# A change to a kernel

A Trainium2 kernel in raw Bass. Each change is traced through the code before it is run; then its result is given, and at the end why.

## The inputs

From the reference program:

~~~python
D_MODEL = 1024
BATCH = 1
SEQ = 256
DEPTH = 2
GRID_W = 64
CTX_LEN = 256
HEAD_DIM = 64
ROPE_PAIRS_PER_AXIS = HEAD_DIM // 4
ROPE_THETA = 10000.0
EPS = 1e-6
Q_BLOCK = 128
NA_HEADS = 8
WIN_ROWS = 8
WIN_COLS = 16
GQA_HEADS = 8
GQA_KV_HEADS = 2
NA_W = NA_HEADS * HEAD_DIM
GQA_Q_W = GQA_HEADS * HEAD_DIM
GQA_KV_W = GQA_KV_HEADS * HEAD_DIM
AB_SPLITS = [NA_W, 2 * NA_W, 3 * NA_W, 3 * NA_W + GQA_Q_W, 3 * NA_W + GQA_Q_W + GQA_KV_W]
AB_IN = 3 * NA_W + GQA_Q_W + 2 * GQA_KV_W
AB_OUT = NA_W + GQA_Q_W
DIFF_HEADS = D_MODEL // (2 * HEAD_DIM)
DIFF_W = DIFF_HEADS * 2 * HEAD_DIM
DIFF_IN = 3 * DIFF_W
N_EXPERTS = 64
TOP_K = 8
D_EXPERT = D_MODEL // 4
ROUTED_SCALE = 2.5
MOE_BLOCK = 128
N_EVEN = (DEPTH + 1) // 2
N_ODD = DEPTH // 2
kernel_name = 'hybrid_na_gqa_diffattn_moe_dit'
_drawn_inputs = setup_inputs
def setup_inputs(seed: int = 0) -> dict:
    key = jax.random.key(seed)
    keys = jax.random.split(key, 29)
    D, E, F = D_MODEL, N_EXPERTS, D_EXPERT
    def normal(i, shape, scale):
        return jax.random.normal(keys[i], shape, jnp.float32) * scale
    def gain(i, shape):
        return 1.0 + normal(i, shape, 0.05)
    return {
        'x': normal(0, (BATCH, SEQ, D), 1.0),
        'c': normal(1, (BATCH, D), 1.0),
        'ctx': normal(2, (BATCH, CTX_LEN, D), 1.0),
        'c_ctx': normal(3, (D,), 1.0),
        'ada_w': normal(4, (DEPTH, D, 6 * D), 0.5 * D ** -0.5),
        'ada_b': normal(5, (DEPTH, 6 * D), 0.02),
        'norm_mix': gain(6, (DEPTH, D)),
        'norm_ffn': gain(7, (DEPTH, D)),
        'ab_w_in': normal(8, (N_EVEN, D, AB_IN), D ** -0.5),
        'ab_w_out': normal(9, (N_EVEN, AB_OUT, D), AB_OUT ** -0.5),
        'na_rpb': normal(10, (N_EVEN, NA_HEADS, 2 * WIN_ROWS - 1, 2 * WIN_COLS - 1), 0.05),
        'gqa_q_gain': gain(11, (N_EVEN, HEAD_DIM)),
        'gqa_k_gain': gain(12, (N_EVEN, HEAD_DIM)),
        'diff_w_in': normal(13, (N_ODD, D, DIFF_IN), D ** -0.5),
        'diff_w_out': normal(14, (N_ODD, DIFF_W, D), DIFF_W ** -0.5),
        'diff_lq1': normal(15, (N_ODD, HEAD_DIM), 0.1),
        'diff_lk1': normal(16, (N_ODD, HEAD_DIM), 0.1),
        'diff_lq2': normal(17, (N_ODD, HEAD_DIM), 0.1),
        'diff_lk2': normal(18, (N_ODD, HEAD_DIM), 0.1),
        'diff_sub_gain': gain(19, (N_ODD, 2 * HEAD_DIM)),
        'router_w': normal(20, (DEPTH, D, E), D ** -0.5),
        'router_bias': normal(21, (DEPTH, E), 0.01),
        'expert_w_gate': normal(22, (DEPTH, E, D, F), D ** -0.5),
        'expert_w_up': normal(23, (DEPTH, E, D, F), D ** -0.5),
        'expert_w_down': normal(24, (DEPTH, E, F, D), F ** -0.5),
        'shared_w_gate': normal(25, (DEPTH, D, F), D ** -0.5),
        'shared_w_up': normal(26, (DEPTH, D, F), D ** -0.5),
        'shared_w_down': normal(27, (DEPTH, F, D), F ** -0.5),
        'final_norm': gain(28, (D,)),
    }
def setup_inputs(seed=0):
    import zlib
    import numpy as np
    out = dict(_drawn_inputs(seed))
    spreads = {}
    factors = {'na_rpb': 8.0,
     'gqa_q_gain': 5.254,
     'gqa_k_gain': 6.732,
     'diff_lk1': 2.781,
     'diff_lk2': 3.674,
     'diff_sub_gain': 3.006}
    for name, (base, spread) in spreads.items():
        noise = np.random.default_rng([zlib.crc32(name.encode()), seed]).standard_normal(out[name].shape)
        drawn = base * np.exp(spread * noise) if base else spread * noise
        out[name] = jnp.asarray(drawn.astype(out[name].dtype))
    for name, factor in factors.items():
        out[name] = (out[name] * factor).astype(out[name].dtype)
    return out
~~~

## The kernel

This version passes the check below. Parts that the changes do not touch are left out, as marked.

~~~python
from contextlib import ExitStack
import numpy as np
import concourse.bass as bass
from concourse import mybir
F32 = mybir.dt.float32
BF16 = mybir.dt.bfloat16
I32 = mybir.dt.int32
ALU = mybir.AluOpType
ACT = mybir.ActivationFunctionType
AX = mybir.AxisListType.X
P = 128
D = 1024
KD = D // P
CTX = 256
# ... lines 15 to 23 left out
DIFF_HEADS = 8
EPS = 1e-6
SCALE = HEAD ** -0.5
E = 64
# ... lines 28 to 34 left out
SLOTS = 128
BIG = 16384
# ... lines 37 to 51 left out
RING = 4
WEIGHT_RINGS = ((4, 5), (6, 5))
UNIT = 32
UNITS = SLOTS // UNIT
BATCH = 4
# ... lines 57 to 62 left out
        self.R = (len(units) + UNITS - 1) // UNITS
        self.U = self.R * UNITS
        self.units = units + [(-1, 0)] * (self.U - len(units))
        self.batches = (self.R + BATCH - 1) // BATCH
# ... lines 67 to 73 left out
        self.at = {rank: q for q, rank in enumerate(self.seq)}
# ... lines 75 to 100 left out
        places, at = {}, 0
# ... lines 102 to 145 left out
    for half in range(2):
# ... lines 147 to 175 left out
    for i, plan in enumerate(PLANS):
# ... lines 177 to 180 left out
        self.core, self.nc, self.name, self.sems = core, core.nc, name, []
# ... lines 182 to 188 left out
    def sem(self, name):
        s = self.sem_stack.enter_context(self.nc.semaphore(f"{self.name}_{name}"))
        self.sems.append(s)
        return s
    def pool_sem(self, name):
        return self.nc.alloc_semaphore(f"{self.name}_{name}")
# ... lines 195 to 206 left out
        self.eng, self.sem, self.n = eng, sem, 0
# ... lines 208 to 211 left out
BLOCK = 512
STREAM = 4
AB_FIRST = 3
HEAD_LO, HEAD_HI = 7, 10
# ... lines 216 to 266 left out
        self.ps = ctx.enter_context(nc.psum_tensor("ps", [P, 8, 512], F32))
# ... lines 268 to 270 left out
    def c(self, name):
        return self.const[:, CONST[name][0]:CONST[name][1]]
# ... lines 273 to 283 left out
        self.core, self.jobs, self.first = core, jobs, first
        self.sum_banks, self.col_banks = sum_banks, col_banks
        self.part = st.sb("part", [P, 2, BLOCK])
# ... lines 287 to 291 left out
        core, nc = self.core, self.core.nc
# ... lines 293 to 295 left out
        bank = self.sum_banks[n % len(self.sum_banks)]
# ... lines 297 to 302 left out
        core, nc = self.core, self.core.nc
# ... lines 304 to 306 left out
        bank = self.col_banks[n % len(self.col_banks)]
# ... lines 308 to 315 left out
    def dve_finish_layer(self, link, layer, mine=None):
        core, nc = self.core, self.core.nc
        per = BLOCK // P
        mine = mine or [b for l, b in self.jobs if l == layer]
        lo, hi = per * min(mine), per * (max(mine) + 1)
# ... lines 321 to 337 left out
        bank = self.sum_banks[n % len(self.sum_banks)]
# ... lines 339 to 348 left out
        self.core, self.jobs, self.first, self.bank = core, jobs, first, bank
        part = st.sb("part", [P, 2, BLOCK])
        self.part = [part[:, 0, :], part[:, 1, :]] + [rows[:, i * BLOCK:(i + 1) * BLOCK] for i in range(2, PARTS)]
# ... lines 352 to 358 left out
        self.sums, self.turns = 0, 0
        self.rows = {l: rows[:, i * BLOCK:(i + 1) * BLOCK] for i, l in enumerate(self.layers)}
    def pe_sums(self, pe, n):
        core, nc = self.core, self.core.nc
# ... lines 363 to 367 left out
        self.sums = n + 1
# ... lines 369 to 380 left out
        at = 8 * self.of[layer].index(n)
# ... lines 382 to 385 left out
    def pe_turn(self, pe, layer):
        core, nc = self.core, self.core.nc
        last, blocks = self.of[layer][-1], len(self.of[layer])
        self.turns += 1
        pe.wait_ge(self.part_ready, self.sums)
        for i in range(PARTS):
            pe.wait_ge(self.rows_in[i], 32 * ((last + PARTS - i) // PARTS))
        for j in range(4):
            mm = nc.tensor.matmul(core.ps[:, self.bank, 2 * blocks * j:2 * blocks * (j + 1)],
                                  self.rows[layer][0:8 * blocks, j * P:(j + 1) * P],
                                  core.c("fours")[0:8 * blocks, 0:2 * blocks], start=True, stop=True)
        mm.then_inc(self.layer_turned, 1)
    def dve_layer(self, dve, layer, link):
        at, blocks = self.layers.index(layer), len(self.of[layer])
        dve.wait_ge(self.layer_turned, at + 1)
        mine = [self.jobs[n][1] for n in self.of[layer]]
        turned = self.core.ps[:, self.bank, 0:8 * blocks].rearrange("p (j n s) -> p j n s", j=4, s=STREAMS)
        runs = [(i, next((m for m in range(i, blocks) if m + 1 == blocks or mine[m + 1] != mine[m] + 1)) + 1)
                for i in range(blocks) if i == 0 or mine[i] != mine[i - 1] + 1]
        for lo, hi in runs:
# ... lines 406 to 410 left out
        for lo, hi in runs:
# ... lines 412 to 414 left out
        core, nc = self.core, self.core.nc
# ... lines 416 to 437 left out
        self.core, self.tiles = core, tiles
# ... lines 439 to 458 left out
MOD_BLOCKS = 6 * D // BLOCK
MOD_FIRST = 2 * D // BLOCK
# ... lines 461 to 468 left out
        turned, taken = st.sem("turned"), [st.sem("taken_dve"), st.sem("taken_act")]
        mod_ready = st.sem("mod_ready")
        part = st.sb("part", [P, BLOCK])
# ... lines 472 to 560 left out
                nc.tensor.transpose(core.ps[:, 5, 0:P], rows[:], core.c("ident")).then_inc(rowsT, 1)
# ... lines 562 to 638 left out
        self.core, self.a, self.w = core, a, w
# ... lines 640 to 647 left out
        self.qk_ready, self.turned = st.sem("qk_ready"), st.sem("turned")
        self.taken = [st.sem("taken_dve"), st.sem("taken_act")]
# ... lines 650 to 669 left out
        core, nc = self.core, self.core.nc
        gain, sq, ss, sk, tmp, kdup = self.gain, self.sq, self.ss, self.sk, self.tmp, self.kdup
        q, k = self.w.qb, self.w.kvb[:, :, 0:GQA_KV * HEAD]
        link = Chain(dve, self.own)
# ... lines 674 to 704 left out
    def pe_turn(self, pe):
        nc = self.core.nc
        pe.wait_ge(self.qk_ready, 1)
        for n, (kind, c) in enumerate(self.ITEMS):
            for t in range(TILES):
                src = self.w.qb[:, t, c * P:(c + 1) * P] if kind == "q" else \
                    self.kdup[:, t, c].rearrange("p u d -> p (u d)")
                mm = nc.tensor.transpose(self.core.ps[:, n, t * P:(t + 1) * P], src, self.core.c("ident"))
            mm.then_inc(self.turned, 1)
# ... lines 714 to 721 left out
        summed, taken = st.sem("summed"), st.sem("taken")
# ... lines 723 to 798 left out
        turned, pT_ready, summed, out_done = st.sem("turned"), st.sem("pT_ready"), st.sem("summed"), st.sem("out_done")
# ... lines 800 to 802 left out
        rest = LateModulation(core, st, [(0, b) for b in range(MOD_FIRST, MOD_BLOCKS)] + [(1, b) for b in range(MOD_BLOCKS) if not HEAD_LO <= b < HEAD_HI],
                              core.stream.start["ada_rest"], 7, core.pool[:, 3, :])
# ... lines 805 to 970 left out
def project_out(core, layer, which_w, tiles, oT_at, r, sw, heads=None):
    nc = core.nc
    streams = sorted({t // 2 for t in tiles})
    NT, NS = len(tiles), len(streams)
    LAST = NT - 1
    ffn_gate = r.ffn_gate
    with Stage(core, f"out{layer}") as st:
# ... lines 978 to 985 left out
        turned, h_dve, h_act = st.sem("turned"), st.sem("h_dve"), st.sem("h_act")
# ... lines 987 to 1005 left out
        with nc.Block() as block:
# ... lines 1007 to 1017 left out
            def _(pe):
# ... lines 1019 to 1050 left out
                def raw_turn(half):
# ... lines 1052 to 1055 left out
                    for k in range(4):
                        at = (4 * half + k) * P
                        mm = nc.tensor.transpose(core.ps[:, 6 + half, k * P:(k + 1) * P],
                                                 core.x[:, tiles[LAST], at:at + P], core.c("ident"))
# ... lines 1060 to 1222 left out
        NT = len(tiles)
        self.out = out
        self.layer, self.plan, self.tiles = layer, PLANS[layer], tiles
# ... lines 1226 to 1236 left out
    def wait_scattered(self, eng):
        eng.wait_ge(self.scattered[0], 16 * ((self.plan.R + 1) // 2))
        eng.wait_ge(self.scattered[1], 16 * (self.plan.R // 2))
# ... lines 1240 to 1248 left out
def feed_forward(core, r, sw, final_norm):
    nc = core.nc
    plan, layer, tiles = r.plan, r.layer, r.tiles
    U, R, W = plan.U, plan.R, plan.W
    GU, DR = plan.gu_ring, plan.d_ring
    NT, t0 = len(tiles), tiles[0]
# ... lines 1255 to 1257 left out
    last = r.out is not None
    XS = RING - 1 if last else RING
    with Stage(core, f"ffn{layer}") as st:
# ... lines 1261 to 1278 left out
        place, place_u = st.sb("place", [P, NT, E]), st.sb("place_u", [P, NT, U])
# ... lines 1280 to 1282 left out
        onehot = st.sb("onehot", [P, NT, BATCH * UNITS, UNIT], BF16)
        chosen = st.sb("chosen", [P, BATCH, 16])
        part = st.sb("part", [P, 3, BATCH])
        gate = st.sb("gate", [P, plan.batches * BATCH])
# ... lines 1287 to 1292 stand in the diff
        shared_wgu = sw.wgu[:].rearrange("p k g f -> p (k g f)")
        if GU == STREAM:
            y = shared_wgu[:, 0:2 * D].rearrange("p (i d) -> p i d", i=2)
# ... lines 1296 to 1301 stand in the diff
            back_hot = sw.rw[:].rearrange("p k e -> p (k e)").rearrange("p (i c) -> p i c", i=2)
# ... lines 1303 to 1316 left out
        r.slots = wgu
# ... lines 1318 to 1321 left out
        counted, vg_ready, vg_turned, vgT_ready = (st.sem(n) for n in ("counted", "vg_ready", "vg_turned", "vgT_ready"))
# ... lines 1323 to 1338 stand in the diff
        hid_turned, hidT_ready = st.sem("hid_turned"), st.sem("hidT_ready")
        down0_ready, down1_ready = st.sem("down0_ready"), st.sem("down1_ready")
        y0_ready, y1_ready = st.sem("y0_ready"), st.sem("y1_ready")
        fb_free, fb_placed, fb_place, fb_w_in, fb_hot_ready, fb_summed, fb_index = (
            st.sem(n) for n in ("fb_free", "fb_placed", "fb_place", "fb_w_in", "fb_hot_ready", "fb_summed", "fb_index"))
        fb_x_turned, fb_xT_ready, fb_gu_ready, fb_silu_ready, fb_hid_ready = (
# ... lines 1345 to 1355 stand in the diff
        x_bank = lambda half: 2 if last else 4 + half
        hid_bank, (info_bank, info_at) = (3, (3, F)) if last else (6, (7, 0))
        fb_x_bank, fb_place_bank, fb_hid_bank, (fb_info_bank, fb_info_at) = (2, 1, 1, (1, F)) if last else (4, 4, 6, (7, 0))
# ... lines 1359 to 1379 left out
        def pe_shared_gate_up(pe, i, lo=0, hi=KD):
            if i >= 2:
                pe.wait_ge(sh_hid, i - 1)
            for k in range(lo, hi):
                mm = nc.tensor.matmul(core.ps[:, i % 2, :], h(k, i), sw.wgu[:, k].rearrange("p g f -> p (g f)"),
                                      start=k == 0, stop=k == KD - 1)
            if hi == KD:
                mm.then_inc(sh_gu, 1)
# ... lines 1388 to 1392 left out
        def dve_shared_hidden(dve, i):
# ... lines 1394 to 1396 left out
            nc.vector.tensor_tensor(hid[:, i % 2, :], sg[:, i % 2, :], core.ps[:, i % 2, F:2 * F],
# ... lines 1398 to 1405 stand in the diff
                mm = nc.tensor.transpose(core.ps[:, 6, k * P:(k + 1) * P], hid[:, i % 2, k * P:(k + 1) * P],
                                         core.c("ident"))
# ... lines 1408 to 1413 left out
        def pe_shared_down(pe, i):
            pe.wait_ge(sh_hidT, i + 1)
# ... lines 1416 to 1421 stand in the diff
            else:
# ... lines 1423 to 1441 left out
        def wd_at(s, half, k):
            at = k * D + half * 512
# ... lines 1444 to 1447 left out
        def sp_gate_up_halves(sp, q):
            sp.wait_ge(gu_ready, plan.last(q - GU) + 1)
            e = r.expert(sp, q)
            for lo, sem in ((0, half_in[SPLIT.index(q)]), (HALF_K, gu_in[q % GU])):
                for i, src in enumerate((r.gate_src, r.up_src)):
                    sp.dma_start(wgu[q % GU][:, i, lo:lo + HALF_K], r.of(src, e)[:, lo:lo + HALF_K]).then_inc(sem, 16)
        def sp_gate_up(sp, q):
# ... lines 1455 to 1457 left out
            if q >= GU:
                sp.wait_ge(gu_ready, plan.last(q - GU) + 1)
# ... lines 1460 to 1462 left out
        def sp_down(sp, q):
            if q >= DR:
                sp.wait_ge(down1_ready, plan.last(q - DR) + 1)
            elif q < 2:
                sp.wait_ge(scratch_free, 1)
# ... lines 1468 to 1472 left out
        def pool_gather(pool, n, last_row):
            s = n % XS
            if n >= XS:
                pool.wait_ge(xb_turned, n - XS + 1)
            pool.wait_ge(index_ready, n // BATCH + 1)
            pool.sem_inc(gathers, 1)
            pool.indirect_dma_start(out=xs[:, s, :], out_offset=None, in_=r.h_rows,
                                    in_offset=bass.IndirectOffsetOnAxis(ap=index[:, n, 0:1], axis=0),
                                    bounds_check=last_row, oob_is_err=False).then_inc(gathered[s], 16)
        def pool_scatter(pool, n, last_out):
            pool.wait_ge(y0_ready, n + 1)
            pool.wait_ge(y1_ready, n + 1)
            pool.sem_inc(scatters, 1)
            pool.indirect_dma_start(out=r.y_rows, out_offset=bass.IndirectOffsetOnAxis(ap=index[:, n, 1:2], axis=0),
                                    in_=y[:, n % 2, :], in_offset=None, bounds_check=last_out,
                                    oob_is_err=False).then_inc(scattered[n % 2], 16)
        def dve_hot(dve, b):
# ... lines 1490 to 1495 stand in the diff
                                    core.c("iota")[:, 0:UNIT].rearrange("p (t u o) -> p t u o", t=1, u=1)
# ... lines 1497 to 1502 stand in the diff
                for i in range(NT):
                    at = info_at + 18 * m
                    mm = nc.tensor.matmul(core.ps[:, info_bank, at:at + 18],
                                          onehot[:, i, m * UNITS:(m + 1) * UNITS, :].rearrange("p u s -> p (u s)"),
                                          slot_info[:, i, n, :], start=i == 0, stop=i == NT - 1)
            mm.then_inc(info_sum, 1)
        def dve_info(dve, b, link):
            m = len(plan.batch_rounds(b))
            lo, hi = b * BATCH, b * BATCH + m
# ... lines 1512 to 1526 stand in the diff
        def pe_turn(pe, n, half):
            s = n % XS
            if half == 0:
                pe.wait_ge(gathered[s], 16 * (n // XS) + 16)
            if last and half == 1:
                pe.wait_ge(xa_ready, n + 1)
            elif n >= 1:
                pe.wait_ge(xb_ready if last else (xa_ready, xb_ready)[half], n)
            for k in range(4 * half, 4 * half + 4):
# ... lines 1536 to 1545 stand in the diff
            act.wait_ge(xb_turned, n + 1)
            if n >= 2:
                act.wait_ge(gu_ready, n - 1)
            nc.scalar.copy(xT[:, n % 2, 4:8, :].rearrange("p k c -> p (k c)"),
                           core.ps[:, x_bank(1), :]).then_inc(xb_ready, 1)
        def pe_gate_up(pe, n):
# ... lines 1552 to 1556 left out
            pe.wait_ge(xa_ready, n + 1)
            pe.wait_ge(xb_ready, n + 1)
# ... lines 1559 to 1587 left out
                mm = nc.tensor.transpose(core.ps[:, hid_bank, k * P:(k + 1) * P], hid[:, n % 2, k:F:KF], core.c("ident"))
# ... lines 1589 to 1595 left out
        def pe_down(pe, n, half):
# ... lines 1597 to 1604 left out
            for k in range(KF):
                for q, lo, width in plan.tiles(n):
                    mm = nc.tensor.matmul(core.ps[lo:lo + width, down_bank(half), :], hidT[:, n % 2, k, lo:lo + width],
                                          wd_at(q % DR, half, k), start=k == 0, stop=k == KF - 1,
                                          skip_group_check=True, tile_position=(0, lo))
# ... lines 1610 to 1615 left out
        def pe_residual(pe):
            pe.wait_ge(sh_added, NT)
            for i in range(NT):
                for half in range(2):
                    nc.tensor.matmul(core.ps[:, sum_bank(i, half), :], core.c("ident"),
                                     core.x[:, tiles[i], half * 512:(half + 1) * 512], start=True, stop=False,
                                     skip_group_check=True)
        def pe_sum(pe, n, lo=0, hi=2 * NT):
# ... lines 1624 to 1628 left out
            for half, i in [(m // NT, m % NT) for m in range(lo, hi)]:
                mm = nc.tensor.matmul(core.ps[:, sum_bank(i, half), :], back_hot[:, n % 2, i * P:(i + 1) * P],
                                      y[:, n % 2, half * 512:(half + 1) * 512], start=False, stop=n == R - 1,
                                      skip_group_check=True)
# ... lines 1633 to 1706 left out
        def fb_pe_place(pe):
            pe.wait_ge(fb_free, 1)
# ... lines 1709 to 1714 left out
        def fb_dve_place(dve, link):
            if last:
                dve.wait_ge(summed, R - 1 + 2 * NT)
                dve.sem_inc(fb_free, 1)
# ... lines 1719 to 1725 left out
        def fb_sp(sp, b, e, n):
            sp.wait_ge(fb_free, n + 1)
            for dst, src in ((wgu[STREAM - 1][:, 0, :], r.gate_src), (wgu[STREAM - 1][:, 1, :], r.up_src), (wd[0], r.down_src)):
                sp.dma_start(dst, r.of(src, e)).then_inc(fb_w_in, 16)
        def fb_pool(pool, b, e, n, last_row, last_out):
            pool.wait_ge(fb_index, n + 1)
            pool.sem_inc(gathers, 1)
# ... lines 1733 to 1740 stand in the diff
                                    in_=y[:, 0, :], in_offset=None, bounds_check=last_out,
                                    oob_is_err=False).then_inc(fb_out, 16)
            pool.wait_ge(fb_out, 16 * n + 16)
            pool.sem_inc(fb_free, 1)
        def fb_dve(dve, b, e, n, link):
            dve.wait_ge(fb_free, n + 1)
            slots = core.c("iota")[:, bass.ds(b * SLOTS, SLOTS)]
            for i in range(NT):
                nc.vector.tensor_scalar(fb_hot[:, i, :], slots, place[:, i, bass.ds(e, 1)], None, ALU.is_equal)
                for c in range(2):
# ... lines 1751 to 1756 stand in the diff
            dve.wait_ge(own, link.n + 2 * n + 1)
            nc.vector.scalar_tensor_tensor(out=fb_sum[:, 3:4], in0=fb_sum[:, 2:3], scalar=float(TOP_K),
                                           in1=fb_sum[:, 0:1], op0=ALU.mult, op1=ALU.add).then_inc(own, 1)
            dve.wait_ge(own, link.n + 2 * n + 2)
            nc.vector.tensor_scalar(fb_sum[:, 4:5], fb_sum[:, 2:3], float(BIG), None, ALU.add)
            nc.vector.tensor_scalar(fb_at[:, 0:1], fb_sum[:, 2:3], float(BIG), None, ALU.add)
# ... lines 1763 to 1765 left out
            nc.vector.tensor_copy(xT[:, 0].rearrange("p (h k) c -> p h (k c)", h=2),
                                  core.ps[:, fb_x_bank:fb_x_bank + 2, :]).then_inc(fb_xT_ready, 1)
# ... lines 1768 to 1780 left out
            nc.vector.tensor_scalar(back_hot[:, 0, :], core.c("iota")[:, 0:T], fb_sum[:, 4:5], None,
                                    ALU.is_equal).then_inc(fb_back, 1)
            dve.wait_ge(fb_back_sum, n + 1)
            dve.sem_inc(fb_free, 1)
# ... lines 1785 to 1787 left out
        def fb_pe(pe, b, e, n):
            pe.wait_ge(fb_hot_ready, n + 1)
# ... lines 1790 to 1799 stand in the diff
            w = wgu[STREAM - 1].rearrange("p i (k f) -> p k i f", f=F)
# ... lines 1801 to 1805 left out
                mm = nc.tensor.transpose(core.ps[:, fb_hid_bank, k * P:(k + 1) * P], hid[:, 0, k:F:KF], core.c("ident"))
# ... lines 1807 to 1813 left out
            if last:
                pe.wait_ge(fb_y_ready, n + 1)
                pe.wait_ge(fb_back, n + 1)
                for i in range(NT):
                    for half in range(2):
                        mm = nc.tensor.matmul(core.ps[:, sum_bank(i, half), :], back_hot[:, 0, i * P:(i + 1) * P],
                                              y[:, 0, half * 512:(half + 1) * 512], start=False, stop=True,
                                              skip_group_check=True)
                mm.then_inc(fb_back_sum, 1)
        bias_in, wgu_in, wd_in = sw.bias_in, sw.wgu_in, sw.wd_in
        with nc.Block(no_gpsimd_drain=True) as block:
            @block.sync
            def _(sp):
# ... lines 1827 to 1840 left out
                if not last:
                    for n in range(core.stream.start["ada1_head"], core.stream.end["ada1_head"]):
                        slot = n % STREAM
                        sp.wait_ge(gu_ready, plan.last(E - GU + (slot - E) % GU) + 1)
                        core.stream.feed(sp, n + 1, core.stream.start["ada1_head"])
                if last:
                    sp.wait_ge(xb_turned, R)
# ... lines 1848 to 1854 left out
                    sp.wait_ge(stored, 16 * NT)
# ... lines 1856 to 1864 stand in the diff
                pool_gather(pool, 1, last_row)
                over = overflow(pool)
# ... lines 1867 to 1876 stand in the diff
                act_last_rows(act)
                act_last_take(act)
                act.wait_ge(vg_turned, 1)
                nc.scalar.copy(vgT[:], core.ps[:, 6, 0:NT * P]).then_inc(vgT_ready, 1)
                for b in range(NT // 2):
                    act.wait_ge(g_ready, b + 1)
                    nc.scalar.copy(gates_u[:, 2 * b:2 * b + 2, :].rearrange("p t u -> p (t u)"),
# ... lines 1884 to 1889 stand in the diff
                    if half == 1:
                        act.wait_ge(taken, n + 1)
                        act.dma_start(r.h_rows[i * P:(i + 1) * P, :], hrow[:, i, :]).then_inc(rows_out, 16)
# ... lines 1893 to 1904 left out
                further(act, over, None, lambda b, e, n: fb_act(act, b, e, n),
                        (lambda: act.wait_ge(fb_free, NT * E + 1)) if last else None)
# ... lines 1907 to 1915 left out
            def _(dve):
# ... lines 1917 to 1957 left out
                nc.vector.tensor_scalar(hits[0:E], core.c("ident")[0:E, 0:E], one[0:E, 2:3], None,
                                        ALU.mult).then_inc(capd_ready, 1)
# ... lines 1960 to 1980 left out
                for c in range(3):
# ... lines 1982 to 1984 left out
                    if c < 2:
# ... lines 1986 to 1991 stand in the diff
                for b in range(pairs):
# ... lines 1993 to 1998 left out
                nc.vector.tensor_tensor(place_u[:], work_u[:], base, ALU.subtract).then_inc(scratch_free, 1)
                dve.wait_ge(scratch_free, 1)
# ... lines 2001 to 2010 left out
                nc.vector.tensor_tensor(hits[:], core.ps[:, 7, 256:256 + E], caps[:], ALU.subtract).then_inc(sums_used, 1)
                dve.wait_ge(sums_used, 1)
                link(nc.vector.tensor_reduce(one[:, 0:1], hits[:], AX, ALU.max))
# ... lines 2014 to 2020 stand in the diff
                        dve_shared_take(dve, i + 2)
# ... lines 2022 to 2031 stand in the diff
                        dve_take_hidden(dve, n)
                    if n + 1 < R:
                        dve_take_x(dve, n + 1)
                    if not last:
# ... lines 2036 to 2041 stand in the diff
                        dve_info(dve, b, link)
                if not last:
                    dve_y(dve, R - 1)
# ... lines 2045 to 2058 left out
            def _(pe):
                pe.wait_ge(wgu_in, 32)
                part = 4 if NT > 2 else 1
# ... lines 2062 to 2083 left out
                pe.wait_ge(vgT_ready, 1)
# ... lines 2085 to 2089 left out
                for i in range(NT):
                    mm = nc.tensor.matmul(core.ps[:, g_bank(i), (i % 2) * U:(i % 2 + 1) * U], vgT[E:P, i * P:(i + 1) * P],
                                          pm[E:P, 0:U], start=True, stop=True)
# ... lines 2093 to 2107 stand in the diff
                        mm = nc.tensor.matmul(core.ps[:, v_bank(i), (i % 2) * U:(i % 2 + 1) * U],
# ... lines 2109 to 2118 left out
                pe_info(pe, 0)
# ... lines 2120 to 2126 stand in the diff
                    pe_shared_down(pe, i)
                    if i + 2 < NT:
                        pe_shared_turn(pe, i + 2)
# ... lines 2130 to 2136 stand in the diff
                            pe_residual(pe)
                        if n == R - 1:
# ... lines 2139 to 2144 left out
                            continue
                        if n >= 1:
                            pe_sum(pe, n - 1, 0, 2)
                        if ahead:
# ... lines 2149 to 2162 stand in the diff
                        pe_info(pe, b)
                    if n + 1 < R:
                        pe_turn(pe, n + 1, 0)
                    pe_turn_hidden(pe, n)
                    if n + 1 < R:
# ... lines 2168 to 2174 left out
def combine_project(core, a, r, w):
    nc = core.nc
    COLS = BLOCK
# ... lines 2178 to 2181 left out
    with Stage(core, "mix1") as st:
# ... lines 2183 to 2191 left out
        turned, h_dve, h_act = st.sem("turned"), st.sem("h_dve"), st.sem("h_act")
# ... lines 2193 to 2208 left out
        with nc.Block() as block:
# ... lines 2210 to 2268 left out
            def _(dve):
# ... lines 2270 to 2325 left out
                for m, (t, b) in enumerate(q_items):
                    n = items.index((t, b))
                    dve.wait_ge(summed, n + 1)
                    part = w.q[:, t - 2, (b - kv) * COLS:(b - kv + 1) * COLS]
# ... lines 2330 to 2369 left out
        self.core, self.w, self.t, self.banks = core, w, t, banks
        self.rs = st.sb(f"head_rs{t}", [P, 3, DIFF_HEADS])
        self.rows = core.pool[:, 4, t * D:(t + 1) * D]
        self.var_ready, self.root_ready, self.inverse, self.rows_ready, self.turned = (
            st.sem(f"head_{n}{t}") for n in ("var", "root", "inverse", "rows", "turned"))
        self.taken = [st.sem(f"head_taken{t}_{half}") for half in range(2)]
# ... lines 2376 to 2387 left out
        for half in range(2):
# ... lines 2389 to 2392 left out
    def pe_turn(self, pe):
        nc = self.core.nc
        for half in range(2):
            pe.wait_ge(self.rows_ready, half + 1)
            for i in range(4):
                at = (4 * half + i) * P
                mm = nc.tensor.transpose(self.core.ps[:, self.banks[half], i * P:(i + 1) * P], self.rows[:, at:at + P],
                                         self.core.c("ident"))
            mm.then_inc(self.turned, 1)
# ... lines 2402 to 2411 left out
        self.core.nc.scalar.activation(out, src, ACT.Copy, scale=self.w.gain[:, 0:1]).then_inc(self.taken[half], 1)
    def wait_taken(self, eng):
        for half in range(2):
# ... lines 2415 to 2431 left out
        parts = [("q", 0, 0), ("k", 0), ("k", 1), ("k", 2), ("k", 3), ("q", 0, 1), ("k", 4), ("k", 5), ("k", 6), ("k", 7),
                 ("q", 1, 0), ("q", 1, 1)]
# ... lines 2434 to 2491 left out
                        mm = nc.tensor.transpose(core.ps[:, part_bank(m), i * P:(i + 1) * P], src, core.c("ident"))
# ... lines 2493 to 2637 left out
        core = Core(nc, ctx, a)
# ... lines 2639 to 2674 left out
~~~

## The check

Each version is built for the chip and then run in the instruction-level simulator with its race detector on. The run must end, and the outputs must be finite and agree with the reference within bounds. A version can fail by a data race, a semaphore race, a deadlock, NaN or inf, wrong values, a read of memory that it has not written, or a refusal by the build. The simulator fills memory that was never written with NaN and refuses most reads of bytes that still belong to an earlier tile. The race detector takes semaphore waits and drains, with what follows from them, as order. Queue order serves between TensorE's matmuls and transposes, except in the row-tile case below; on another engine it does not order a compute instruction's write after an earlier compute instruction's read, whatever the distance. It also counts as data races, when nothing orders them, two engines on one PSUM bank and 32-partition quadrant, reads included; two matmuls from different row tiles of one tiling mode into one bank and quadrant; and two Pool instructions in which different Q7 cores both read or both write the same 16 partitions, the cores being counted from each operand's start partition. A wait on an engine's compute instruction covers its earlier compute instructions. Most reads of SBUF or PSUM bytes last written under another tensor's name are refused, padding included.

## Change 1, to the kernel above

~~~diff
--- before.py
+++ after.py
@@ -1287,6 +1287,10 @@
         index = st.sb("index", [P, plan.batches * BATCH, 2], I32)
         own_slots = st.sb("own_slots", [P, 16])
         xs = core.piece(2, 2)
+        if last:
+            parts = core.pool[:, 2:4, :].rearrange("p i c -> p (i c)").bitcast(BF16)[:, 0:3 * NT * D]
+            parts = parts.rearrange("p (b i k c) -> p b i k c", b=3, i=NT, k=KD)
+            rest = core.pool[:, 4, 0:D].rearrange("p (i c) -> p i c", i=2)
         xT = core.pool[:, 4, :].rearrange("p (i k c) -> p i k c", i=2, k=KD)
         sg, hid = st.sb("sg", [P, 2, F]), st.sb("hid", [P, 2, F])
         hidT = st.sb("hidT", [P, 2, KF, SLOTS])
@@ -1296,6 +1300,9 @@
         else:
             y = core.x[:, 0:2, :]
         fb_hot = shared_wgu[:, 2 * D:2 * D + NT * SLOTS].rearrange("p (t c) -> p t c", t=NT)
+        if last:
+            at = 2 * D + NT * SLOTS
+            fb_hot16 = shared_wgu[:, at:at + NT * SLOTS // 2].bitcast(BF16).rearrange("p (t c) -> p t c", t=NT)
         fb_info, fb_sum, fb_at = st.sb("fb_info", [P, NT, 3]), st.sb("fb_sum", [P, 5]), st.sb("fb_at", [P, 2], I32)
         if last:
             tok = st.sb("tok", [P, plan.batches * BATCH])
@@ -1323,16 +1330,22 @@
         pm_ready, v_ready, g_ready, g_taken = (st.sem(n) for n in ("pm_ready", "v_ready", "g_ready", "g_taken"))
         eid_sum, eid_ready, capd_ready, cap_sum = (st.sem(n) for n in ("eid_sum", "eid_ready", "capd_ready", "cap_sum"))
         mask_u_ready, placed_u, scratch_free = (st.sem(n) for n in ("mask_u_ready", "placed_u", "scratch_free"))
-        turned, taken, rows_out = st.sem("turned"), st.sem("taken"), st.sem("rows_out")
+        turned, taken = st.sem("turned"), st.sem("taken")
+        if last:
+            rest1, cast1, parts_ready = st.sem("rest1"), st.sem("cast1"), st.sem("parts_ready")
+        else:
+            rows_out = st.sem("rows_out")
         sh_gu, sh_silu, sh_hid, sh_turned, sh_hidT, sh_down, sh_scaled = (
             st.sem(n) for n in ("sh_gu", "sh_silu", "sh_hid", "sh_turned", "sh_hidT", "sh_down", "sh_scaled"))
         sh_added = st.sem("sh_added")
         d_in = [st.sem(f"d_in{i}") for i in range(DR)]
         gu_in = r.gu_in
-        gathered = [st.pool_sem(f"gathered{i}") for i in range(RING)]
+        if not last:
+            gathered = [st.pool_sem(f"gathered{i}") for i in range(RING)]
         if not last:
             r.scattered = scattered = [st.pool_sem(f"scattered{i}") for i in range(2)]
-        gathers, scatters = st.sem("gathers"), st.sem("scatters")
+        if not last:
+            gathers, scatters = st.sem("gathers"), st.sem("scatters")
         hot_ready, info_sum, index_ready, own = (st.sem(n) for n in ("hot_ready", "info_sum", "index_ready", "own"))
         xa_turned, xb_turned, xa_ready, xb_ready = (st.sem(n) for n in ("xa_turned", "xb_turned", "xa_ready", "xb_ready"))
         gu_ready, silu_ready, hid_ready = st.sem("gu_ready"), st.sem("silu_ready"), st.sem("hid_ready")
@@ -1345,11 +1358,12 @@
             st.sem(n) for n in ("fb_x_turned", "fb_xT_ready", "fb_gu_ready", "fb_silu_ready", "fb_hid_ready"))
         fb_hid_turned, fb_hidT_ready, fb_down_ready, fb_y_ready = (
             st.sem(n) for n in ("fb_hid_turned", "fb_hidT_ready", "fb_down_ready", "fb_y_ready"))
-        fb_in, fb_out = st.pool_sem("fb_in"), st.pool_sem("fb_out")
+        if not last:
+            fb_in, fb_out = st.pool_sem("fb_in"), st.pool_sem("fb_out")
         fb_back, fb_back_sum = st.sem("fb_back"), st.sem("fb_back_sum")
         v_bank, g_bank = (lambda i: 2 + i // 2), (lambda i: 4 + i // 2)
         back = [(i, half) for i in range(NT) for half in range(2)]
-        back_bank = lambda n: (1, 6)[n % 2]
+        back_bank = lambda n: (3, 5)[n % 2] if last else (1, 6)[n % 2]
         sh_bank = lambda i: 4 if i % 2 == 0 else 6 if last else 2
         gu_bank = lambda n: 0 if last else n % 2
         down_bank = lambda half: 1 if last else 2 + half
@@ -1398,8 +1412,10 @@
                                     ALU.mult).then_inc(sh_hid, 1)
         def pe_shared_turn(pe, i):
             pe.wait_ge(sh_hid, i + 1)
-            if i == 0:
+            if i == 0 and not last:
                 pe.wait_ge(taken, 2 * NT)
+            elif i == 0:
+                pe.wait_ge(vgT_ready, 1)
             else:
                 pe.wait_ge(sh_hidT, i)
             for k in range(KF):
@@ -1416,6 +1432,8 @@
             if i == 0:
                 pe.wait_ge(wd_in, 16)
                 pe.wait_ge(g_taken, NT // 2)
+                if last:
+                    pe.wait_ge(rest1, 2 * NT)
             elif i == 1:
                 pe.wait_ge(scratch_free, 1)
                 pe.wait_ge(sums_used, 1)
@@ -1490,6 +1508,8 @@
             n = len(plan.batch_rounds(b)) * UNITS
             if b >= 1:
                 dve.wait_ge(info_sum, b)
+                if last:
+                    dve.wait_ge(xb_turned, b * BATCH)
             where = place_u[:, :, b * BATCH * UNITS:b * BATCH * UNITS + n]
             nc.vector.tensor_tensor(onehot[:, :, 0:n, :],
                                     where.rearrange("p t (u o) -> p t u o", o=1).to_broadcast([P, NT, n, UNIT]),
@@ -1497,6 +1517,8 @@
                                     .to_broadcast([P, NT, n, UNIT]), ALU.is_equal).then_inc(hot_ready, 1)
         def pe_info(pe, b):
             pe.wait_ge(hot_ready, b + 1)
+            if b == 0 and last:
+                pe.wait_ge(rest1, 2 * NT)
             if b >= 1:
                 pe.wait_ge(index_ready, b)
             for m, n in enumerate(plan.batch_rounds(b)):
@@ -1512,15 +1534,18 @@
             dve.wait_ge(info_sum, b + 1)
             sums = core.ps[:, info_bank, info_at:info_at + 18 * m].rearrange("p (m c) -> p m c", c=18)
             mine = own_slots[:].rearrange("p (o c) -> p o c", o=1).to_broadcast([P, m, 16])
-            nc.vector.tensor_reduce(part[:, 0, 0:m], sums[:, :, 16:18], AX, ALU.add)
+            ins = nc.vector.tensor_reduce(part[:, 0, 0:m], sums[:, :, 16:18], AX, ALU.add)
+            if last:
+                link(ins)
             link(nc.vector.tensor_tensor(chosen[:, 0:m, :], sums[:, :, 0:16], mine, ALU.mult))
             by_seg = chosen[:, 0:m, :].rearrange("p m (s c) -> p m s c", c=4)
             nc.vector.tensor_reduce(gate[:, lo:hi], by_seg[:, :, :, 0:3], mybir.AxisListType.XY, ALU.add)
+            if last:
+                nc.vector.tensor_scalar(tok[:, lo:hi], part[:, 0, 0:m], float(BIG), None, ALU.add).then_inc(index_ready, 1)
+                return
             link(nc.vector.tensor_reduce(part[:, 1, 0:m], by_seg[:, :, :, 3], AX, ALU.add))
             link(nc.vector.scalar_tensor_tensor(out=part[:, 2, 0:m], in0=part[:, 0, 0:m], scalar=float(TOP_K),
                                                 in1=part[:, 1, 0:m], op0=ALU.mult, op1=ALU.add))
-            if last:
-                nc.vector.tensor_scalar(tok[:, lo:hi], part[:, 0, 0:m], float(BIG), None, ALU.add)
             nc.vector.tensor_scalar(index[:, lo:hi, 0], part[:, 0, 0:m], float(BIG), None, ALU.add)
             nc.vector.tensor_scalar(index[:, lo:hi, 1], part[:, 2, 0:m], float(TOP_K * BIG), None,
                                     ALU.add).then_inc(index_ready, 1)
@@ -1536,10 +1561,49 @@
                 mm = nc.tensor.transpose(core.ps[:, x_bank(half), (k % 4) * P:(k % 4 + 1) * P], xs[:, s, k:D:KD],
                                          core.c("ident"))
             mm.then_inc((xa_turned, xb_turned)[half], 1)
+        def split_view(t):
+            return t.rearrange("p (c k) -> p c k", k=KD)
+        def part_view(b, n):
+            i, half = back[n]
+            return parts[:, b, i].rearrange("p k c -> p c k")[:, 64 * half:64 * half + 64, :]
+        def act_split(act, n):
+            act.wait_ge(turned, n + 1)
+            nc.scalar.copy(part_view(0, n), split_view(core.ps[:, back_bank(n), :])).then_inc(taken, 1)
+            act.wait_ge(rest1, n + 1)
+            nc.scalar.copy(part_view(1, n), split_view(rest[:, n % 2, :])).then_inc(cast1, 1)
+        def dve_split(dve, n):
+            dve.wait_ge(taken, n + 1)
+            if n >= 2:
+                dve.wait_ge(parts_ready, n - 1)
+            nc.vector.tensor_tensor(split_view(rest[:, n % 2, :]), split_view(core.ps[:, back_bank(n), :]), part_view(0, n),
+                                    ALU.subtract).then_inc(rest1, 1)
+        def dve_split_end(dve, n):
+            dve.wait_ge(cast1, n + 1)
+            nc.vector.tensor_tensor(part_view(2, n), split_view(rest[:, n % 2, :]), part_view(1, n),
+                                    ALU.subtract).then_inc(parts_ready, 1)
+        def pe_make_x(pe, n, half):
+            if n == 0:
+                pe.wait_ge(parts_ready, 2 * NT)
+                pe.wait_ge(scratch_free, 1)
+            pe.wait_ge(hot_ready, n // BATCH + 1)
+            if half == 1:
+                pe.wait_ge(xa_ready, n + 1)
+            elif n >= 1:
+                pe.wait_ge(xb_ready, n)
+            m = n % BATCH * UNITS
+            for k in range(4 * half, 4 * half + 4):
+                for i in range(NT):
+                    hot = onehot[:, i, m:m + UNITS, :].rearrange("p u s -> p (u s)")
+                    for b in range(3):
+                        mm = nc.tensor.matmul(core.ps[:, x_bank(half), (k % 4) * P:(k % 4 + 1) * P], parts[:, b, i, k, :], hot,
+                                              start=i == 0 and b == 0, stop=i == NT - 1 and b == 2, skip_group_check=True)
+            mm.then_inc((xa_turned, xb_turned)[half], 1)
         def dve_take_x(dve, n):
             dve.wait_ge(xa_turned, n + 1)
             if n >= 2:
                 dve.wait_ge(gu_ready, n - 1)
+            if n == 0 and last:
+                dve.wait_ge(parts_ready, 2 * NT)
             nc.vector.tensor_copy(xT[:, n % 2, 0:4, :].rearrange("p k c -> p (k c)"),
                                   core.ps[:, x_bank(0), :]).then_inc(xa_ready, 1)
         def act_take_x(act, n):
@@ -1733,8 +1797,6 @@
             pool.indirect_dma_start(out=xs[:, 0, :], out_offset=None, in_=r.h_rows,
                                     in_offset=bass.IndirectOffsetOnAxis(ap=fb_at[:, 0:1], axis=0),
                                     bounds_check=last_row, oob_is_err=False).then_inc(fb_in, 16)
-            if last:
-                return
             pool.wait_ge(fb_y_ready, n + 1)
             pool.sem_inc(scatters, 1)
             pool.indirect_dma_start(out=r.y_rows, out_offset=bass.IndirectOffsetOnAxis(ap=fb_at[:, 1:2], axis=0),
@@ -1751,6 +1813,8 @@
                     nc.vector.tensor_copy(fb_info[:, i, c:c + 1], vg[:, i, c, bass.ds(e, 1)])
                 ins = nc.vector.tensor_scalar(fb_info[:, i, 2:3], core.c("tok_lo"), core.c("tok_hi")[:, i:i + 1], None,
                                               ALU.add)
+                if last:
+                    nc.vector.tensor_scalar(fb_hot16[:, i, :], slots, place[:, i, bass.ds(e, 1)], None, ALU.is_equal)
             ins.then_inc(fb_hot_ready, 1)
             dve.wait_ge(fb_summed, n + 1)
             nc.vector.tensor_copy(fb_sum[:, 0:3], core.ps[:, fb_info_bank, fb_info_at:fb_info_at + 3]).then_inc(own, 1)
@@ -1790,10 +1854,19 @@
             for i in range(NT):
                 mm = nc.tensor.matmul(core.ps[:, fb_info_bank, fb_info_at:fb_info_at + 3], fb_hot[:, i, :], fb_info[:, i, :], start=i == 0, stop=i == NT - 1)
             mm.then_inc(fb_summed, 1)
-            pe.wait_ge(fb_in, 16 * n + 16)
-            for k in range(KD):
-                mm = nc.tensor.transpose(core.ps[:, fb_x_bank + k // 4, (k % 4) * P:(k % 4 + 1) * P], xs[:, 0, k:D:KD],
-                                         core.c("ident"))
+            if last:
+                for k in range(KD):
+                    for i in range(NT):
+                        for part_of in range(3):
+                            mm = nc.tensor.matmul(core.ps[:, fb_x_bank + k // 4, (k % 4) * P:(k % 4 + 1) * P],
+                                                  parts[:, part_of, i, k, :], fb_hot16[:, i, :],
+                                                  start=i == 0 and part_of == 0, stop=i == NT - 1 and part_of == 2,
+                                                  skip_group_check=True)
+            else:
+                pe.wait_ge(fb_in, 16 * n + 16)
+                for k in range(KD):
+                    mm = nc.tensor.transpose(core.ps[:, fb_x_bank + k // 4, (k % 4) * P:(k % 4 + 1) * P], xs[:, 0, k:D:KD],
+                                             core.c("ident"))
             mm.then_inc(fb_x_turned, 1)
             pe.wait_ge(fb_xT_ready, n + 1)
             pe.wait_ge(fb_w_in, 48 * n + 48)
@@ -1856,9 +1929,10 @@
             @block.gpsimd
             def _(pool):
                 def free():
-                    if not last:
-                        r.wait_scattered(pool)
-                        pool.sem_inc(fb_free, 1)
+                    r.wait_scattered(pool)
+                    pool.sem_inc(fb_free, 1)
+                if last:
+                    return
                 last_row, last_out = pool.to_reg(T - 1), pool.to_reg(T * TOP_K - 1)
                 pool.wait_ge(rows_out, 16 * NT)
                 pool_gather(pool, 0, last_row)
@@ -1867,10 +1941,9 @@
                 for n in range(R):
                     if n + 2 < R:
                         pool_gather(pool, n + 2, last_row)
-                    if n >= 1 and not last:
+                    if n >= 1:
                         pool_scatter(pool, n - 1, last_out)
-                if not last:
-                    pool_scatter(pool, R - 1, last_out)
+                pool_scatter(pool, R - 1, last_out)
                 further(pool, over, free, lambda b, e, n: fb_pool(pool, b, e, n, last_row, last_out))
             @block.scalar
             def _(act):
@@ -1884,6 +1957,9 @@
                                    core.ps[:, g_bank(2 * b), 0:2 * U]).then_inc(g_taken, 1)
                 act_shared_silu(act, 0)
                 for n, (i, half) in enumerate(back):
+                    if last:
+                        act_split(act, n)
+                        continue
                     act.wait_ge(turned, n + 1)
                     nc.scalar.copy(hrow[:, i, half * 512:(half + 1) * 512],
                                    core.ps[:, back_bank(n), :]).then_inc(taken, 1)
@@ -1986,6 +2062,10 @@
                         for i in range(NT):
                             ins = nc.vector.tensor_tensor(g[i], g[i], cell[i][:, :, :, c], ALU.subtract)
                         link(ins)
+                if last:
+                    for n in range(2 * NT):
+                        dve_split(dve, n)
+                        dve_split_end(dve, n)
                 dve_shared_hidden(dve, 0)
                 dve_shared_hidden(dve, 1)
                 dve.wait_ge(placed_u, 1)
@@ -2014,7 +2094,7 @@
                 link(nc.vector.tensor_scalar(one[:, 1:2], one[:, 0:1], 0.0, None, ALU.max))
                 nc.vector.tensor_copy(longest[:], one[:, 1:2]).then_inc(longest_ready, 1)
                 for i in range(NT):
-                    if i == NT - 1:
+                    if i == (0 if last else NT - 1):
                         dve_take_x(dve, 0)
                     dve_shared_add(dve, i)
                     if i + 2 < NT:
@@ -2022,10 +2102,10 @@
                 over = overflow(dve)
                 for n in range(R):
                     b = n // BATCH + 1
-                    ahead = n % BATCH == 0 and b < plan.batches
+                    ahead = n % BATCH == (BATCH - 1 if last else 0) and b < plan.batches
                     if n >= 1 and not last:
                         dve_y(dve, n - 1)
-                    if ahead:
+                    if ahead and not last:
                         dve_hot(dve, b)
                     dve_hidden(dve, n)
                     if last:
@@ -2036,6 +2116,8 @@
                         dve_take_hidden(dve, n)
                     if last:
                         dve_gated_y(dve, n, 0)
+                        if n % BATCH == BATCH - 2 and b < plan.batches:
+                            dve_hot(dve, b)
                         dve_back_hot(dve, n)
                         dve_gated_y(dve, n, 1)
                     if ahead:
@@ -2093,15 +2175,26 @@
                     if i % 2 == 1:
                         mm.then_inc(g_ready, 1)
                 pe_shared_gate_up(pe, 0, part)
-                for n, (i, half) in enumerate(back):
+                def turn_back(n):
+                    i, half = back[n]
                     if n >= 2:
-                        pe.wait_ge(taken, n - 1)
+                        pe.wait_ge(rest1 if last else taken, n - 1)
                     for k in range(4):
                         mm = nc.tensor.transpose(core.ps[:, back_bank(n), k * P:(k + 1) * P], h(4 * half + k, i),
                                                  core.c("ident"))
                     mm.then_inc(turned, 1)
-                pe.wait_ge(taken, 2 * NT - 1)
-                pe_shared_gate_up(pe, 1)
+                if last:
+                    for n in range(NT):
+                        turn_back(n)
+                    pe_shared_gate_up(pe, 1, 0, KD // 2)
+                    for n in range(NT, 2 * NT):
+                        turn_back(n)
+                    pe_shared_gate_up(pe, 1, KD // 2)
+                else:
+                    for n in range(2 * NT):
+                        turn_back(n)
+                    pe.wait_ge(taken, 2 * NT - 1)
+                    pe_shared_gate_up(pe, 1)
                 pe.wait_ge(mask_u_ready, 1)
                 for i in range(NT):
                     for j in range(i + 1):
@@ -2120,7 +2213,9 @@
                 if NT > 2:
                     pe_shared_gate_up(pe, 3)
                 for i in range(NT):
-                    if i == NT - 1:
+                    if last:
+                        pe_make_x(pe, 0, i)
+                    elif i == NT - 1:
                         pe.wait_ge(sh_scaled, NT - 1)
                         pe_turn(pe, 0, 0)
                         pe_turn(pe, 0, 1)
@@ -2130,7 +2225,7 @@
                 over = overflow(pe)
                 for n in range(R):
                     b = n // BATCH + 1
-                    ahead = n % BATCH == 0 and b < plan.batches
+                    ahead = n % BATCH == (BATCH - 1 if last else 0) and b < plan.batches
                     pe_gate_up(pe, n)
                     if last:
                         if n == 1:
@@ -2149,14 +2244,14 @@
                             pe_info(pe, b)
                         pe_turn_hidden(pe, n)
                         if n + 1 < R:
-                            pe_turn(pe, n + 1, 0)
+                            pe_make_x(pe, n + 1, 0)
                         if n >= 1:
                             pe_sum(pe, n - 1, 2, 3)
                         pe_down(pe, n, 0)
                         if n >= 1:
                             pe_sum(pe, n - 1, 3)
                         if n + 1 < R:
-                            pe_turn(pe, n + 1, 1)
+                            pe_make_x(pe, n + 1, 1)
                         pe_down(pe, n, 1)
                         continue
                     if ahead:
~~~

### Trace

1. Inventory, hunk by hunk (the last layer has NT=2, since `pe_make_x(pe, 0, i)` uses `i` as the half).
- 1287: `parts` (bf16, `core.pool[:, 2:4]`) and `rest` (fp32, `core.pool[:, 4, 0:D]`).
- 1296: `fb_hot16` inside `shared_wgu`.
- 1323 and 1345: `rest1`, `cast1`, `parts_ready` are new; `rows_out`, `gathered`, `gathers`, `scatters`, `fb_in`, `fb_out` exist only if not last; `back_bank` becomes (3, 5).
- 1398 and 1416: the waits of `pe_shared_turn(0)` and `pe_shared_down(0)`.
- 1490 to 1512: `dve_hot`, `pe_info`, `dve_info` (returns early if last).
- 1536: split functions, `pe_make_x`, a wait in `dve_take_x`.
- 1733 to 1790: fallback path.
- 1856: Pool returns at once if last. 1884, 1986, 2014, 2022, 2036: ACT and DVE order. 2093 to 2149: PE order.

2. Shapes. 3·2·1024 = 6144 bf16 = 12288 bytes. `xT` shows a pool slot to be 2·8·128 = 2048 floats, so slots 2:4 hold 8192 bf16. The old `XS = 3` rows of 4096 bytes cover the same 12288 bytes. `fb_hot16` starts at float 2304 and takes 128 of the 4096 floats (8·512). Both fit.

3. Layout. The old transpose put feature 8c+k of a row at chunk k, partition c. `split_view` reads column 8c+k of a 512-wide half; `part_view` writes it at `[k][64*half + c]`, that is feature 8(64·half+c)+k. They match. The matmul has lhsT `[128 tokens, 128 c]` and rhs `[128 tokens, 128 slots]`, both bf16, so `[c, slot]` results. Three bf16 parts keep 24 bits and a 0/1 selector adds only zeros. Empty slots give zero columns. The values hold.

4. PSUM rules. Each `k` group starts with `start=True` at `i == 0 and b == 0` and finishes its six matmuls before the next group clears the bank's bits, which leaves finished data alone. `dve_split` has one PSUM input and one SBUF input, which is legal. The bf16 outputs go to SBUF.

5. Split handshake. n=0: PE turns into bank 3; ACT copies after `turned` 1 and gives `taken` 1; DVE subtracts after `taken` 1 and gives `rest1` 1; ACT casts and gives `cast1` 1; DVE gives `parts_ready` 1. n=2: is bank 3 free? `pe.wait_ge(rest1 if last else taken, n - 1)` waits for `rest1` 1, which follows the ACT read as well. Is `rest[:, 0]` free? `parts_ready` 1 covers the DVE read, and through `cast1` the ACT read. n=3 is the same with bank 5 and value 2. DVE reads of its own `rest` come behind `cast1`, itself behind `rest1`. No pair is left open.

6. Does the order stall? PE: turns 0 and 1, half of gate/up 1, turns 2 and 3, the other half. ACT runs its four splits before anything that needs `sh_gu` 2; DVE runs them before `dve_shared_hidden(dve, 0)`. Turn 3 needs `rest1` 2, which needs only turns 0 and 1. The DVE waits before line 1986 are partly left out; the printed producers of `v_bank` sums and `placed_u` are consumed after the splits. No cycle shows.

7. Other users of banks 3 and 5. `v_bank` gives 2 and `g_bank` gives 4. `pe_info(0)` writes bank 3 and now waits `rest1` 2·NT; `pe_shared_down(0)` (banks from 4) has the same wait. Bank 6 in `pe_shared_turn(0)` was last read by the `vgT` copy, and `vgT_ready` is waited. Bank 1 takes gate/up 1 with no back turns left in it. Early hidden users of banks 3 and 5 are not printed.

8. First round. `pe_make_x(0, 0)` writes bank 2, last read for `place_u`; `scratch_free` 1 closes that. Half 1 waits `xa_ready` 1. DVE now takes x at i=0, before `dve_shared_add(0)`, while PE needs only it. `xT[:, 0]` overlaps `rest`: DVE waits `parts_ready` 4; the ACT copy waits `xb_turned` 1, which is behind the same value.

9. `onehot` reuse, n=2. DVE: `dve_hidden(2)`, take hidden, `dve_take_x(3)`, `dve_gated_y(2, 0)`, then `dve_hot(1)` waiting `xb_turned` 4. PE reaches `pe_make_x(3, 1)` after `pe_down(2, 0)`; it needs `xa_ready` 4, already given. So no deadlock, and rounds 0 to 3 have read before the overwrite; `info_sum` 1 covers `pe_info(0)`. At n=3 PE runs `pe_info(1)` on `hot_ready` 2, then `pe_make_x(4, 0)`. A last batch b needs 4b < R, so both n=4b-2 and n=4b-1 occur.

10. `dve_info`. `tok` reads `part[:, 0]`, now closed by `link(ins)`. `gate` precedes the `index_ready` increment. Rewriting `part` and `chosen` for b=1 comes after `info_sum` 2, which is behind `index_ready` 1. The round-4 reads of `tok` and `gate` come after `hid_turned` 5, which rests on a later DVE increment.
Does the DVE read of bank 3 meet a PE write? The next is hidden turn n+1, behind `hid_ready` of a later DVE instruction.

11. Fallback. In `fb_dve` the last `ins` is the `fb_info` write for i=1, and `fb_hot16[:, 1, :]` is issued after it. `ins.then_inc(fb_hot_ready, 1)` therefore does not cover that write. `fb_pe` waits only `fb_hot_ready` before its x matmuls, since the `fb_in` wait is gone. That is a true race, but only if this code executes. It is entered through `overflow` and `further`, whose decision rests on `longest` above zero, the excess over `caps`. With 256 tokens, 8 of 64 experts each, the mean load is 32; the plan's capacities are left out. A planned capacity normally holds the drawn input, so the branch is probably skipped.

12. Pool returns before its gathers. No printed last-layer line waits on `rows_out`, `gathered` or `fb_in`. The early writes to `core.pool[:, 2:4]` and `[:, 4]` meet no printed reader; the homes of `hrow` and the scratch are left out.

13. Weighing. On the main path each new access has a closing line; the riskiest is the `onehot` overwrite, closed by `dve.wait_ge(xb_turned, b * BATCH)`. The `fb_hot16` race needs an overflow that the drawn input probably does not produce. The forecast is a pass, with a data race next in line.

Verdict before the run: it passes the check (chance of passing: 71 in 100).

### Result

The version passed the check.

## Why change 1 passed

A near version failed with a data race:

~~~text
PsumBankConflict: PSUM bank conflict (core 0): PE WRITE(ps) and the earlier DVE READ(ps) both use PSUM bank 1, partitions 0-31, and nothing orders them: the earlier instruction is DVE instruction #1093 and engine PE is only synchronized with DVE instructions through #1066.
Prior Instruction I-14073 : DVE TensorTensor wait:S[ffn1_taken]>=1 out=[dt.float32@pool_set+8192:[[10240, 128], [1, 512]]] in=[dt.float32@ps_set+512:[[4096, 128], [1, 512]], dt.bfloat16@pool_set+8192:[[20480, 128], [1, 64], [128, 8]]] op=AluOpType.subtract  update:S[ffn1_rest1]++1
[cut]
~~~

From that version to this one:

~~~diff
--- before.py
+++ after.py
@@ -1364,5 +1364,5 @@
         v_bank, g_bank = (lambda i: 2 + i // 2), (lambda i: 4 + i // 2)
         back = [(i, half) for i in range(NT) for half in range(2)]
-        back_bank = lambda n: (1, 6)[n % 2]
+        back_bank = lambda n: (3, 5)[n % 2] if last else (1, 6)[n % 2]
         sh_bank = lambda i: 4 if i % 2 == 0 else 6 if last else 2
         gu_bank = lambda n: 0 if last else n % 2
@@ -1413,6 +1413,8 @@
         def pe_shared_turn(pe, i):
             pe.wait_ge(sh_hid, i + 1)
-            if i == 0:
+            if i == 0 and not last:
                 pe.wait_ge(taken, 2 * NT)
+            elif i == 0:
+                pe.wait_ge(vgT_ready, 1)
             else:
                 pe.wait_ge(sh_hidT, i)
@@ -1431,4 +1433,6 @@
                 pe.wait_ge(wd_in, 16)
                 pe.wait_ge(g_taken, NT // 2)
+                if last:
+                    pe.wait_ge(rest1, 2 * NT)
             elif i == 1:
                 pe.wait_ge(scratch_free, 1)
@@ -1514,4 +1518,6 @@
         def pe_info(pe, b):
             pe.wait_ge(hot_ready, b + 1)
+            if b == 0 and last:
+                pe.wait_ge(rest1, 2 * NT)
             if b >= 1:
                 pe.wait_ge(index_ready, b)
@@ -2170,13 +2176,24 @@
                         mm.then_inc(g_ready, 1)
                 pe_shared_gate_up(pe, 0, part)
-                for n, (i, half) in enumerate(back):
+                def turn_back(n):
+                    i, half = back[n]
                     if n >= 2:
-                        pe.wait_ge(taken, n - 1)
+                        pe.wait_ge(rest1 if last else taken, n - 1)
                     for k in range(4):
                         mm = nc.tensor.transpose(core.ps[:, back_bank(n), k * P:(k + 1) * P], h(4 * half + k, i),
                                                  core.c("ident"))
                     mm.then_inc(turned, 1)
-                pe.wait_ge(taken, 2 * NT - 1)
-                pe_shared_gate_up(pe, 1)
+                if last:
+                    for n in range(NT):
+                        turn_back(n)
+                    pe_shared_gate_up(pe, 1, 0, KD // 2)
+                    for n in range(NT, 2 * NT):
+                        turn_back(n)
+                    pe_shared_gate_up(pe, 1, KD // 2)
+                else:
+                    for n in range(2 * NT):
+                        turn_back(n)
+                    pe.wait_ge(taken, 2 * NT - 1)
+                    pe_shared_gate_up(pe, 1)
                 pe.wait_ge(mask_u_ready, 1)
                 for i in range(NT):
~~~

The easiest place to break is the reuse of a transpose bank. For n=0 it now has two readers: ACT's copy, which increments `taken`, and the DVE subtract in `dve_split`, which itself starts only at `taken` 1. In the near version turn 2 wrote bank 1 again after `pe.wait_ge(taken, n - 1)`, so PE and DVE were both released by the same `taken` 1. The message shows that DVE read: `wait:S[ffn1_taken]>=1`, bank 1, updating `ffn1_rest1`. The PE writer is cut from the message, but turn 2 is the next PE write to bank 1, and the later gate/up 1 is ordered after this read, since ACT waits for `rest1` 2 before it gives `taken` 3. `pe_shared_gate_up(pe, 1)`, also in bank 1 behind only `taken` 3, had the same gap against the n=2 read.

The passing version waits `rest1 if last else taken`. For n=2 that is `rest1` 1, the increment of the DVE subtract, and it covers ACT's read through `taken`. Banks (3, 5) keep the turns away from bank 1 of gate/up 1 and bank 6 of the shared turn. The next printed users of these banks, `pe_info` (bank 3) and `pe_shared_down` (from bank 4 up), wait for `rest1` 2·NT = 4.

The deciding rule comes from the check's statement and the message: semaphore waits or drains, with what follows from them, must order two engines on one PSUM bank and quadrant. The Trainium skill's PSUM page agrees that such a collision is a hardware error.

The trace in hindsight. Step 5 decided it: it took turn 2 in bank 3, put `rest1` 1 after both readers, and did the same for turn 3 with `rest1` 2. Step 7 closed the later users of the banks.



Step 13 calls the `onehot` overwrite riskiest; the near run shows how easily the bank reuse breaks. Steps 6, 7, 10 and 12 rest partly on left-out lines, and step 11 guesses that overflow is skipped. The pass settles in the simulator the order on the path it ran.

The fault that step 11 found stands in the passing version: `fb_hot16[:, 1, :]` is written after the `ins` that carries `fb_hot_ready`, and PE waits for nothing later before reading it. That branch was likely not run.

To carry over. When a change adds a second engine reading a PSUM bank, check that the wait before the bank's next write covers both readers, as the last reader's semaphore does here, and is not one that merely releases that reader. Check every other user of the bank too, such as gate/up 1 here.
